# A change to a kernel

A Trainium2 kernel in raw Bass. Each change is traced through the code before it is run; then its result is given, and at the end why.

## The inputs

From the reference program:

~~~python
D_MODEL = 2048
BATCH = 1
SEQ = 256
DEPTH = 1
MIX_WIDTH = D_MODEL
GDN_WIDTH = MIX_WIDTH // 2
GDN_HEAD_DIM = 128
GDN_HEADS = GDN_WIDTH // GDN_HEAD_DIM
GDN_CHUNK = 64
CONV_WIDTH = 4
RG_WIDTH = MIX_WIDTH - GDN_WIDTH
RG_BLOCKS = 8
RG_BLOCK_DIM = RG_WIDTH // RG_BLOCKS
LRU_C = 8.0
N_GROUPS = 4
EXPERTS_PER_GROUP = 8
N_EXPERTS = N_GROUPS * EXPERTS_PER_GROUP
TOP_K = 2
EXPERT_FF = D_MODEL // 4
NORM_EPS = 1e-6
IN_COLS = 4 * GDN_WIDTH + 2 * GDN_HEADS + 2 * RG_WIDTH
kernel_name = "hymba_gdn_rglru_hmoe_block"
~~~

The reference program's inputs, by name, type and shape:

~~~text
x: float32 [1, 256, 2048]
norm_mix_w: float32 [1, 2048]
w_in: float32 [1, 2048, 6160]
gdn_conv_w: float32 [1, 4, 3072]
gdn_a_log: float32 [1, 8]
gdn_dt_bias: float32 [1, 8]
gdn_norm_w: float32 [1, 128]
rg_conv_w: float32 [1, 4, 1024]
rg_conv_b: float32 [1, 1024]
rg_w_rgate: float32 [1, 8, 128, 128]
rg_b_rgate: float32 [1, 1024]
rg_w_igate: float32 [1, 8, 128, 128]
rg_b_igate: float32 [1, 1024]
rg_lambda: float32 [1, 1024]
rg_norm_w: float32 [1, 1024]
w_out: float32 [1, 2048, 2048]
norm_ffn_w: float32 [1, 2048]
router_w_group: float32 [1, 2048, 4]
router_b_group: float32 [1, 4]
router_w_expert: float32 [1, 2048, 32]
router_b_expert: float32 [1, 32]
expert_w1: float32 [1, 32, 2048, 512]
expert_w3: float32 [1, 32, 2048, 512]
expert_w2: float32 [1, 32, 512, 2048]
norm_final_w: float32 [2048]
~~~

## The kernel

This version passes the check below. Parts that the changes do not touch are left out, as marked.

~~~python
from contextlib import ExitStack
import numpy as np
import concourse.bass as bass
from concourse import mybir
F32 = mybir.dt.float32
F32R = mybir.dt.float32r
I32 = mybir.dt.int32
BF16 = mybir.dt.bfloat16
U32 = mybir.dt.uint32
ALU = mybir.AluOpType
ACT = mybir.ActivationFunctionType
AX = mybir.AxisListType
P = 128
D = 2048
T = 256
NT = T // P
KD = D // P
NH = 8
HD = 128
TAPS = 4
GW = NH * HD
# ... lines 22 to 32 left out
EPS = 1e-6
QSCALE = float(HD) ** -0.5
# ... lines 35 to 42 left out
C_ID = 0
# ... lines 44 to 46 left out
C_ONE = C_TRI + P
# ... lines 48 to 78 left out
        self.eng, self.sem, self.base, self.n = eng, sem, 0, 0
# ... lines 80 to 94 left out
def build(nc, ins, out, slots=SLOTS):
# ... lines 96 to 98 left out
    with ExitStack() as ctx:
        def sb(name, shape, dt=F32):
            return ctx.enter_context(nc.sbuf_tensor(name, shape, dt))
        def sem(name):
            return ctx.enter_context(nc.semaphore(name))
        bank = [ctx.enter_context(nc.psum_tensor(f"bank{i}", [P, 512], F32)) for i in range(8)]
# ... lines 105 to 116 left out
        ew = sb("ew", [P, 6, 4096])
        fw = sb("fw", [P, 6 * 2048])
        hT = sb("hT", [P, KD, T])
        mixT = sb("mixT", [P, KD, T])
        cst = sb("cst", [P, C_END])
        ye = sb("ye", [P, 2, 1024])
        misc = sb("misc", [P, 2688])
# ... lines 124 to 126 left out
            def take(self, *dims):
                n = int(np.prod(dims))
                a = self.ap[:, self.at:self.at + n]
                self.at += n
                assert self.at <= self.size, (self.at, self.size)
                if len(dims) == 1:
                    return a
                names = "abcd"[:len(dims)]
                return a.rearrange(f"p ({' '.join(names)}) -> p {' '.join(names)}", **dict(zip(names, dims)))
        raw = fw[:, 0:RING * PIECE].rearrange("p (s n) -> p s n", s=RING)
        R1 = Region(ew[:, 5, :], 4096)
        R1b = Region(hT[:, :, :].rearrange("p a b -> p (a b)"), 4096)
        R2 = Region(ye[:, :, :].rearrange("p a b -> p (a b)"), 2048)
        R3 = Region(misc[:, :], 2688)
        cq = R1.take(3, T)
        th = R1.take(3, T)
        A = R1.take(2, 3, P)
        Dk = R1.take(3, P)
        vt = R1.take(NT, P)
        yv = R1.take(3, P)
        sq = R1.take(T)
        kjunk = R1.take(NT, P)
        atm = R1b.take(LEVELS, NT, P)
# ... lines 150 to 156 stand in the diff
        xc = R2.take(T)
        gg = R2.take(T)
        sz = R2.take(T)
        zr = R2.take(T)
        lru = R3.take(6, T)
        thz = R3.take(T)
        xr = R3.take(T)
        gl2 = R3.take(T)
        rgw = R3.take(2, P)
        spare = sb("spare", [P, 1024])
        R6 = Region(spare[:, :], 1024)
        prm = R6.take(NQ, NH)
        pc = R6.take(NQ)
        ph = R6.take(NQ)
        gnw = sb("gnw", [P, 1])
        mixw = sb("mixw", [P, KD])
        ffnw = sb("ffnw", [P, KD])
        sums = sb("sums", [P, NT, 4])
# ... lines 175 to 187 stand in the diff
        gb = R1b.take(3, P)
        rows_d = nc.dram_tensor("decay_rows", (16, 3 * P), F32, kind="Internal").ap()
        xn = mixT[:, :, :].rearrange("p (t k) i -> p t (k i)", t=NT)
        R0 = Region(fw[:, RING * PIECE:], 6144)
        junk = R0.take(D)
        wba = R0.take(KD, 16)
        vec = R0.take(2, P)
        bar = R0.take(12, T)
        tkn = R0.take(4, NT, 16)
        lamt = R0.take(6, NH)
        par16 = R0.take(4)
        cmask = R0.take(T)
        x2 = fw[:, 8192:12288].rearrange("p (t d) -> p t d", t=NT)
        hn_hi = [fw_r[:, D:2 * D], fw_r[:, 2 * D:3 * D]]
        hn_lo = [misc_r[:, 0:D], fw_r[:, 0:D]]
        px = fw_r[:, 6144:8192].rearrange("p (q k t) -> p q k t", q=2, k=4)
        wfin = fw[:, 0:D]
        ahead = [fw[:, 6144:8192], spare[:, :]]
        rw = cst[:, C_BIG:C_BIG + KD * 36].rearrange("p (k n) -> p k n", k=KD)
        rb = cst[:, C_BIG + KD * 36:C_BIG + KD * 36 + 36]
# ... lines 208 to 219 left out
        i8u = sb("i8u", [P, NT, 8], U32)
        nrounds = sb("nrounds", [P, 1], I32)
        ffnp = sb("ffnp", [P, KD])
        gs = sb("gs", [P, QUAD])
        tri_one = sb("tri_one", [P, 2 * P], BF16)
        ohs = sb("ohs", [P, NT, NE], BF16)[:, :, :]
        gq = sb("gq", [P, NT, 2, 3])[:, :, :, :]
        R5 = Region(ew[:, 0, :], 4096)
        ewp = [ew[:, 5, :], mixT[:, :, :].rearrange("p a b -> p (a b)"), ew[:, 3, :], ew[:, 4, :], ew[:, 2, :],
# ... lines 229 to 243 left out
        ident = cst[:, C_ID:C_ID + P]
        ones = cst[:, C_ONE:C_ONE + P]
# ... lines 246 to 291 left out
        s_ri = sem("s_ri")
# ... lines 293 to 301 left out
        s_vt = sem("s_vt")
        s_D = sem("s_D")
        s_w = sem("s_w")
        s_aq = sem("s_aq")
        s_sdk = sem("s_sdk")
        s_aa = sem("s_aa")
        s_atm = sem("s_atm")
        s_P = sem("s_P")
        s_Pc = sem("s_Pc")
        s_U = sem("s_U")
        s_T = sem("s_T")
        s_X = sem("s_X")
        s_y0m = sem("s_y0m")
        s_y0 = sem("s_y0")
        s_r1m = sem("s_r1m")
        s_r1 = sem("s_r1")
        s_y1m = sem("s_y1m")
        s_y1 = sem("s_y1")
        s_o = sem("s_o")
        s_oss = sem("s_oss")
# ... lines 322 to 332 stand in the diff
        l_dve = sem("l_dve")
        l_act = sem("l_act")
        l_pool = sem("l_pool")
        s_x2r = sem("s_x2r")
        s_x2 = sem("s_x2")
        s_ffnp = sem("s_ffnp")
        s_rw = sem("s_rw")
        s_hss = sem("s_hss")
        s_sums = sem("s_sums")
        s_rstd = sem("s_rstd")
        s_sumd = sem("s_sumd")
        s_rws = sem("s_rws")
        s_hnH = sem("s_hnH")
        s_hnL = sem("s_hnL")
        s_gsm = sem("s_gsm")
        s_gs = sem("s_gs")
        s_gq0 = sem("s_gq0")
        s_wl = sem("s_wl")
        s_x3 = sem("s_x3")
        s_h2l = sem("s_h2l")
# ... lines 353 to 396 left out
        def _(sp):
# ... lines 398 to 472 left out
            sp.wait_ge(s_mix, 2 * NH)
# ... lines 474 to 516 left out
        def _(pe):
            def mm(o, l, r, start, stop):
                return nc.tensor.matmul(o, l, r, start=start, stop=stop, skip_group_check=True)
            def tr(o, i, n=P):
                return nc.tensor.transpose(o, i, ident[0:n, 0:n])
# ... lines 522 to 538 left out
            for k in range(KD):
                l = mm(bank[4][0:16, 0:T], wba[:, k, :], hT[:, k, :], k == 0, k == KD - 1)
# ... lines 541 to 543 left out
            def project(h):
                for b in range(6):
# ... lines 546 to 550 left out
                    for k in range(KD):
                        mm(o, w[:, 0, k, :], parts[:, 0, k, :], k == 0, False)
                        mm(o, w[:, 0, k, :], parts[:, 1, k, :], False, False)
                        l = mm(o, w[:, 1, k, :], parts[:, 0, k, :], False, k == KD - 1)
# ... lines 555 to 557 left out
            def keys(h):
                pe.wait_ge(s_silu, h * 3 + 2)
                mm(bank[5][:, :], cq[:, 1, 0:P], cq[:, 0:2, :].rearrange("p b i -> p (b i)"), True, True)
                mm(bank[4][:, 0:T], cq[:, 1, P:T], cq[:, 0:2, P:T], True, True).then_inc(s_kk, 1)
            def query_sums(h):
                pe.wait_ge(s_aa, h + 1)
                pe.wait_ge(s_sq2, h + 1)
                for t in range(NT):
                    l = mm(bank[4][:, T + NT + t:T + NT + t + 1], sq[:, t * P:(t + 1) * P], ones[:, 0:1], True, True)
                l.then_inc(s_ssm, 1)
            def values(h):
                pe.wait_ge(s_aq, h + 1)
                pe.wait_ge(s_silu, h * 3 + 3)
                for t in range(NT):
                    l = tr(bank[5][:, t * P:(t + 1) * P], cq[:, 2, t * P:(t + 1) * P])
                l.then_inc(s_vT, 1)
            def gates(h):
                pe.wait_ge(s_rgw, h * 32 + 32)
                pe.wait_ge(s_rx, h + 1)
                pe.wait_ge(s_D, h + 1)
                mm(bank[6][:, 0:T], rgw[:, 0, :], xc, True, True)
                mm(bank[6][:, T:], rgw[:, 1, :], xc, True, True).then_inc(s_rgmm, 1)
            def norms(h):
                pe.wait_ge(s_on, h + 1)
# ... lines 582 to 589 stand in the diff
                    pe.wait_ge(s_atm, h * (LEVELS - 1) + lv)
                    pe.wait_ge(s_T, h * (LEVELS - 1) + lv)
                    if lv == 1:
                        query_sums(h)
                    for t in range(NT):
                        l = mm(bank[3][:, T + t * P:T + (t + 1) * P], atm[:, lv, t, :], tt[:, 0, t, :], True, True)
                    l.then_inc(s_P, 1)
                    fill(4)
                    pe.wait_ge(s_Pc, h * (LEVELS - 1) + lv)
                    if lv < LEVELS - 1:
                        pe.wait_ge(s_X, h * (LEVELS - 1) + lv)
                        for t in range(NT):
                            l = mm(bank[2][:, t * P:(t + 1) * P], tt[:, 1, t, :], pm[:, t, :], True, True)
                    if lv >= LEVELS - 2:
                        for t in range(NT):
                            l = mm(bank[2][:, T + t * P:T + (t + 1) * P], pm[:, t, :], tt[:, 1, t, :], True, True)
                    l.then_inc(s_U, 1)
                    fill(5)
# ... lines 608 to 614 stand in the diff
                if last_done:
                    pe.wait_ge(s_mix, h * 2)
                mm(bank[5][:, 0:P], tt[:, 1, 0, :], vt[:, 0, :], True, True).then_inc(s_y0m, 1)
                fill(4)
                pe.wait_ge(s_y0, h + 1)
                mm(bank[5][:, P:2 * P], A[:, 1, 1, :], yv[:, 0, :], True, True).then_inc(s_r1m, 1)
                pe.wait_ge(s_w, h + 1)
                mm(bank[7][:, 0:P], A[:, 0, 0, :], yv[:, 0, :], True, True)
                mm(bank[7][:, P:T], A[:, 0, 1, :], yv[:, 0, :], False, False)
                fill(4)
                pe.wait_ge(s_r1, h + 1)
                mm(bank[5][:, 2 * P:3 * P], tt[:, 1, 1, :], yv[:, 1, :], True, True).then_inc(s_y1m, 1)
                fill(4)
                pe.wait_ge(s_y1, h + 1)
                mm(bank[7][:, P:T], A[:, 0, 2, :], yv[:, 2, :], False, True).then_inc(s_o, 1)
# ... lines 630 to 638 stand in the diff
            pe.wait_ge(s_barow, 2)
            for q, of in enumerate((8, 9, 7)):
                for t in range(NT):
                    l = tr(bank[7][:, (q * NT + t) * 16:(q * NT + t + 1) * 16],
                           bar[0:16, of, t * P:(t + 1) * P], 16)
            l.then_inc(s_tokT, 1)
            pe.wait_ge(s_barow, 1)
            keys(0)
            gates(0)
            def body(i, first):
                steps = project(i)
                def fill(n):
                    for _ in range(n):
                        next(steps, None)
                heads(i - 1, fill, not first, i)
                square_sums(i - 1)
                keys(i)
                for _ in steps:
                    pass
                gates(i)
            body(1, True)
            with pe.Fori(2, NH) as i:
                body(i, False)
            def wo(m, o, first, last, chunks=range(4)):
                n, c = WOUT[m]
                wait_piece(NH * 6 + m)
                w = wparts[:, m % RING].rearrange("p a (k n) -> p a k n", k=4)
                for k in chunks:
                    for t in range(NT):
                        if first and k == 0 and m in (2, 4, 6):
                            pe.wait_ge(s_x2e[t], m // 2)
                        a = [px[:, q, k, t * P:(t + 1) * P] if c == 0 else parts[:, q, c * 4 + k, t * P:(t + 1) * P]
                             for q in range(2)]
                        mm(o[t][:, :], a[0], w[:, 0, k, :], first and k == 0, False)
                        mm(o[t][:, :], a[0], w[:, 1, k, :], False, False)
                        l = mm(o[t][:, :], a[1], w[:, 0, k, :], False, last and k == 3)
                        if k == 3 and t == NT - 1:
                            l.then_inc(s_proj, 1)
                        elif k == 3 and last and m < 8:
# ... lines 678 to 691 left out
            square_sums(NH - 1)
# ... lines 693 to 705 left out
            def logits(n):
# ... lines 707 to 709 left out
                for k in range(4 * n, 4 * n + 4):
                    for t in range(NT):
                        l = mm(bank[t][:, 0:NG + NE], hT[:, k, t * P:(t + 1) * P], rw[:, k, :],
# ... lines 713 to 728 left out
            def wo_last(t):
                for m in (14, 15):
# ... lines 731 to 733 left out
                    for k in range(4):
                        a = [parts[:, q, c * 4 + k, t * P:(t + 1) * P] for q in range(2)]
                        mm(bank[6 + t][:, :], a[0], w[:, 0, k, :], m == 14 and k == 0, False)
                        mm(bank[6 + t][:, :], a[0], w[:, 1, k, :], False, False)
                        l = mm(bank[6 + t][:, :], a[1], w[:, 0, k, :], False, m == 15 and k == 3)
# ... lines 739 to 748 left out
            def logits_last(t):
                pe.wait_ge(s_h2T, 4 + t)
                for k in range(12, 16):
                    l = mm(bank[t][:, 0:NG + NE], hT[:, k, t * P:(t + 1) * P], rw[:, k, :], False, k == KD - 1)
# ... lines 753 to 765 left out
            def keep_going(n):
                for _ in range(n):
                    mm(bank[4][:, 0:T], tri_one[:, 0:P], tri_one[:, 0:2 * P], True, True)
# ... lines 769 to 774 left out
            mm(bank[5][:, 0:2 * NE], tri, hot, True, False)
            mm(bank[5][:, NE:2 * NE], one, hot[:, 0:NE], False, True)
            mm(bank[5][:, 2 * NE:3 * NE], one, hot[:, 0:NE], True, False)
            mm(bank[5][:, 2 * NE:3 * NE], one, hot[:, NE:], False, True).then_inc(s_rank, 1)
# ... lines 779 to 783 left out
            def gather_group(o, g):
                for c in range(2):
                    for lo in range(2):
                        for t in range(NT):
                            k = 2 * g + c
                            l = mm(o[:, c * T:(c + 1) * T], (hn_lo if lo else hn_hi)[t][:, k * P:(k + 1) * P],
                                   pickr[:, t, :, 0:P], lo == 0 and t == 0, lo == 1 and t == NT - 1)
                l.then_inc(s_xg, 1)
            def gate_slots():
                for pair in range(2):
                    at = pair * 4
                    for to, rows, cols in ((slice(at, at + 4, 3), slice(0, P), slice(0, 3, 2)),
                                           (slice(at + 1, at + 3), slice(SLOTS, SLOTS + P), slice(0, 2))):
                        for t in range(NT):
                            l = mm(bank[7][:, to], pick[:, t, pair, rows], gq[:, t, pair, cols], t == 0, t == NT - 1)
# ... lines 799 to 823 left out
            def combine(n, pair, t):
# ... lines 825 to 829 left out
                for i in range(t * 4, t * 4 + 4):
# ... lines 831 to 836 left out
                    mm(o, w, y_hi[:, col // 2, c], True, False)
                    mm(o, w, y_lo[col // 2][:, c], False, True).then_inc(s_comb, 1)
# ... lines 839 to 853 left out
            def quad(n, q, first, last, ends=None, has_ahead=False):
                for j in range(QUAD):
                    e = pe.snap(n * QUAD + j)
                    for half in range(2):
# ... lines 858 to 863 left out
                        for k in range(KD // 2):
                            if last and j == QUAD - 1 and half == 1 and k == KD // 4:
# ... lines 866 to 869 left out
                            for which in range(2):
                                l = mm(bank[2][which * 64:which * 64 + 64, :],
# ... lines 872 to 880 left out
                    elif j == 3 and not last:
# ... lines 882 to 892 left out
                    if j == 3 and not last:
# ... lines 894 to 900 left out
                    for which in range(2):
                        pe.wait_ge(s_ew[4 + which], e * 16 + 16)
                        w2 = ewp[4 + which].rearrange("p (k n) -> p k n", n=D)
                        for i in range(2):
                            for k in range(2 * which, 2 * which + 2):
                                for side in range(2):
                                    col = (side ^ (j % 2)) * HD2 + i * 512
                                    l = mm(bank[4 + i][side * 64:side * 64 + 64, :], gT[:, k, :],
# ... lines 909 to 924 left out
        def _(act):
# ... lines 926 to 928 left out
            for t in range(NT):
                link(act.activation(junk, xn[:, t], ACT.Square, accum_out=stat[:, t:t + 1]))
            act.activation(stat[:, 2:4], stat[:, 0:2], ACT.Sqrt, scale=1.0 / D, bias=eps_c[:, 0:1]).then_inc(s_xss, 1)
            act.wait_ge(s_par, 1)
            for k2 in range(1, KD // 2, 2):
                act.wait_ge(s_xT, k2 + 1)
                for k in range(2):
                    l = act.activation(hT[:, 2 * k2 + k, :], bank[k2 % 4][:, k * T:(k + 1) * T], ACT.Copy,
                                       scale=mixw[:, 2 * k2 + k:2 * k2 + k + 1])
                l.then_inc(s_hTa, 1)
            for c in range(4):
                act.wait_ge(s_hT, c + 1)
                act.wait_ge(s_hTa, c + 1)
                act.activation(parts[:, 0, c * 4:c * 4 + 4, :], hT[:, c * 4:c * 4 + 4, :], ACT.Copy).then_inc(s_hH, 1)
            def high(g, slot, use, halves=(0, 1)):
# ... lines 944 to 946 left out
                for i in halves:
                    cols = slice(i * PIECE // 2, (i + 1) * PIECE // 2)
                    act.activation(wparts[:, slot, 0, cols], raw[:, slot, cols], ACT.Copy).then_inc(s_high, 1)
# ... lines 950 to 954 left out
            act.activation(lamt[:, 1], lamt[:, 0], ACT.Exp, scale=-1.0).then_inc(s_lex, 1)
            act.wait_ge(s_ba, 1)
            act.activation(bar[0:16, 0], bank[4][0:16, 0:T], ACT.Tanh, scale=0.5).then_inc(s_bath, 1)
            act.wait_ge(s_barow, 1)
            act.activation(bar[0:16, 3], bar[0:16, 2], ACT.Exp, scale=-1.0).then_inc(s_bath, 1)
            def evac(h, b):
                act.wait_ge(s_proj, h * 6 + b + 1)
                src = bank[b % 2][:, 0:T]
                if b == 3:
                    act.activation(thz, src, ACT.Tanh, scale=0.5)
                act.activation((th[:, 0], th[:, 1], th[:, 2], zr, xr, gg)[b], src, ACT.Copy).then_inc(s_evac, 1)
            def tanh_half(h, b):
                act.wait_ge(s_conv, h * 3 + b + 1)
                act.activation(th[:, b], cq[:, b], ACT.Tanh, scale=0.5).then_inc(s_th, 1)
            def squares(h):
                act.wait_ge(s_silu, h * 3 + 2)
                act.activation(sq, cq[:, 0, :], ACT.Square).then_inc(s_sq2, 1)
            def decays(h):
                act.wait_ge(s_gbm, h + 1)
                for q, bias in ((0, Q_NG), (1, Q_OFF), (2, Q_NG + 1)):
                    l = act.activation(Dk[:, q], gb[:, q], ACT.Exp, bias=pc[:, bias:bias + 1])
                l.then_inc(s_D, 1)
            def out_squares(h):
                act.wait_ge(s_o, h + 1)
                for t in range(NT):
                    l = act.activation(junk1, bank[7][:, t * P:(t + 1) * P], ACT.Square, accum_out=oss[:, t:t + 1])
                    link(l)
# ... lines 982 to 998 stand in the diff
                for t in range(NT):
                    l = act.activation(vt[:, t, :], bank[5][:, t * P:(t + 1) * P], ACT.Copy, scale=sdk[:, t:t + 1])
                l.then_inc(s_vt, 1)
            def gates(h):
                act.wait_ge(s_rgmm, h + 1)
                act.wait_ge(s_ph, h + 1)
                act.activation(lru[:, 0], bank[6][:, 0:T], ACT.Tanh, scale=0.5, bias=ph_bias(0)).then_inc(s_ri, 1)
                act.activation(lru[:, 1], bank[6][:, T:], ACT.Tanh, scale=0.5, bias=ph_bias(1)).then_inc(s_ri, 1)
            def gelu_square(h):
                act.wait_ge(s_evac, h * 6 + 6)
                act.activation(gl2, gg, ACT.Square, scale=GELU_C ** 0.5).then_inc(s_gsq, 1)
            def factors(h):
                act.wait_ge(s_la, h + 1)
                act.activation(lru[:, 3], lru[:, 2], ACT.Exp)
                act.activation(lru[:, 4], lru[:, 2], ACT.Exp, scale=2.0)
                act.activation(lru[:, 5], lru[:, 2], ACT.Tanh).then_inc(s_a, 1)
                act.wait_ge(s_gv, h + 1)
                act.activation(gl2, gl2, ACT.Tanh, scale=GELU_S).then_inc(s_gth, 1)
            def key_norms(h):
                act.wait_ge(s_k1, h + 1)
                act.activation(sdk[:, :], k1[:, :], ACT.Sqrt).then_inc(s_sdk, 1)
                act.wait_ge(s_m2, h + 1)
# ... lines 1021 to 1027 stand in the diff
                    act.wait_ge(s_P, h * (LEVELS - 1) + lv)
                    act.activation(pm, bank[3][:, T:].rearrange("p (t i) -> p t i", t=NT), ACT.Copy).then_inc(s_Pc, 1)
                    between(lv)
                act.wait_ge(s_y0m, h + 1)
                act.activation(yv[:, 0, :], bank[5][:, 0:P], ACT.Copy).then_inc(s_y0, 1)
                between(LEVELS)
                act.wait_ge(s_y1m, h + 1)
                act.activation(yv[:, 2, :], bank[5][:, 2 * P:3 * P], ACT.Copy).then_inc(s_y1, 1)
                between(LEVELS + 1)
            def ph_bias(i):
                return ph[:, Q_BR + i:Q_BR + i + 1]
            for b in range(6):
                evac(0, b)
                if b < 5:
                    high(b + RING, b % RING, b // RING + 2)
                if 1 <= b <= 3:
                    tanh_half(0, b - 1)
            squares(0)
            act.wait_ge(s_prm, 2)
            decays(0)
# ... lines 1048 to 1097 left out
            act.wait_ge(s_mix, 8)
            act.activation(px[:, 0], mixT[:, 0:4, :], ACT.Copy).then_inc(s_mixH, 1)
# ... lines 1100 to 1102 left out
            def mix_high():
                act.wait_ge(s_proj, NH * 6)
                for lo, hi in ((8, 12),):
                    act.activation(parts[:, 0, lo:hi, :], mixT[:, lo:hi, :], ACT.Copy).then_inc(s_mixH, 1)
            def mix_high_late():
                act.wait_ge(s_mix, 2 * NH - 2)
                for lo, hi in ((4, 7), (12, 15)):
                    act.activation(parts[:, 0, lo:hi, :], mixT[:, lo:hi, :], ACT.Copy).then_inc(s_mixH, 1)
# ... lines 1111 to 1137 left out
            act.wait_ge(s_mix, 2 * NH)
            act.activation(parts[:, 0].rearrange("p (a b) t -> p a b t", b=NH)[:, :, NH - 1, :],
                           mixT[:, :, :].rearrange("p (a b) t -> p a b t", b=NH)[:, :, NH - 1, :], ACT.Copy)\
# ... lines 1141 to 1143 left out
            def high_rows(t, lo, hi):
                act.activation(hn_hi[t].rearrange("q (k p) -> q k p", k=KD)[:, :, lo:hi],
                               x2[:, t].rearrange("q (p k) -> q k p", k=KD)[:, :, lo:hi], ACT.Copy).then_inc(s_hnH, 1)
            act.wait_ge(s_tri, 1)
            def row_squares(n, t):
                act.activation(junk3, x2[:, t, n * 512:(n + 1) * 512], ACT.Square,
                               accum_out=sums[:, t, n:n + 1]).then_inc(s_sums, 1)
                act.wait_ge(s_sums, n * NT + t + 1)
            for n in range(3):
# ... lines 1153 to 1161 left out
                for i in range(2):
                    l = act.activation(hT[:, 4 * n + 2 * i:4 * n + 2 * i + 2, :],
                                       bank[2 * n + i][:, :].rearrange("p (k i) -> p k i", k=2), ACT.Copy)
# ... lines 1165 to 1167 left out
            for t in range(NT):
# ... lines 1169 to 1171 left out
                act.activation(stat[:, 2 + t:3 + t], stat[:, t:t + 1], ACT.Sqrt, scale=1.0 / D, bias=eps_c[:, 0:1])\
# ... lines 1173 to 1176 left out
                act.activation(hT[:, 12:16, t * P:(t + 1) * P], bank[6 + t][:, :].rearrange("p (k i) -> p k i", k=4),
                               ACT.Copy).then_inc(s_h2T, 1)
            high_rows(1, 96, P)
            act.wait_ge(s_gex, 1)
            for t in range(NT):
                act.activation(le[:, t, 0:NG], lg[:, t, 0:NG], ACT.Exp, bias=gts[:, t, 0:1],
# ... lines 1183 to 1188 left out
            def gate_slots(n):
                act.wait_ge(s_gsm, n + 1)
                for side in range(2):
                    rows = slice(side * 64, side * 64 + SLOTS)
                    l = act.activation(gs[rows, :].rearrange("p (a b) -> p a b", b=2),
                                       bank[7][rows, 0:8].rearrange("p (a b) -> p a b", b=4)[:, :, 2 * side:2 * side + 2],
                                       ACT.Copy)
                l.then_inc(s_gs, 1)
            def gathered(n, banks):
                for g in (1, 3, 5, 7):
                    act.wait_ge(s_xg, n * 8 + g + 1)
                    for c in range(2):
                        l = act.activation(xT[:, 2 * g + c, :], bank[banks[g]][:, c * T:(c + 1) * T], ACT.Copy,
                                           scale=ffnp[:, 2 * g + c:2 * g + c + 1])
                    l.then_inc(s_xeA, 1)
            def quad(n, last):
                for j in range(QUAD):
# ... lines 1206 to 1209 left out
                    act.activation(hs, bank[2][:, :], ACT.Copy, scale=gs[:, j:j + 1]).then_inc(s_hs, 1)
                    act.wait_ge(s_HT, e + 1)
                    act.activation(eth, bank[3][:, :].rearrange("p (k i) -> p k i", k=FC)[:, :, 0:SLOTS],
                                   ACT.Tanh, scale=0.5).then_inc(s_eth, 1)
                    if j == 1:
                        act.wait_ge(s_placeT_mm, n + 1)
                        for pair in range(2):
                            l = act.activation(placeT[:, pair].rearrange("p v t -> p (v t)"), bank[6 + pair][:, :],
                                               ACT.Copy)
                        l.then_inc(s_placeT, 1)
                    if j == 3 and not last:
# ... lines 1221 to 1223 left out
                    for i in range(2):
# ... lines 1225 to 1228 left out
                        for side in range(2):
                            act.activation(y_hi[side * 64:side * 64 + 64, side ^ (j % 2), i * 512:(i + 1) * 512],
                                           bank[4 + i][side * 64:side * 64 + 64, :], ACT.Copy).then_inc(s_yeA, 1)
# ... lines 1232 to 1237 left out
            act.activation(stat[:, 6:7], eps_c[:, 0:1], ACT.Sqrt)
            for t in range(NT):
                act.wait_ge(s_add[t], rounds * (4 * NP))
                link(act.activation(junk2, x2[:, t], ACT.Square, accum_out=stat[:, t:t + 1]))
                act.activation(stat[:, 2 + t:3 + t], stat[:, t:t + 1], ACT.Sqrt, scale=1.0 / D,
                               bias=eps_c[:, 0:1]).then_inc(s_frt, 1)
        @block.vector
        def _(dve):
            link = Link(dve, l_dve)
            V = nc.vector
            def log1p(out_, u, tmp, x2_, r_):
                link(V.tensor_scalar(tmp, u, 2.0, None, ALU.add))
                link(V.reciprocal(r_, tmp))
# ... lines 1251 to 1256 left out
            V.memset(eps_c[:, 0:1], EPS)
            V.memset(eps_c[:, 1:2], 4 * EPS)
# ... lines 1259 to 1273 left out
            link(V.reciprocal(stat[:, 4:6], stat[:, 2:4]))
# ... lines 1275 to 1337 left out
                V.scalar_tensor_tensor(cq[:, b], th[:, b], 1.0, cq[:, b], ALU.add, ALU.mult).then_inc(s_silu, 1)
            def conv_rx(h):
                dve.wait_ge(s_evac, h * 6 + 5)
                conv_taps(h, xc, xr, "rx", s_rx)
            def silu_z(h):
                V.scalar_tensor_tensor(sz, thz, 1.0, zr, ALU.add, ALU.mult)
            def head_params(h):
                V.tensor_copy(ph[:, :], prm[:, :, h]).then_inc(s_ph, 1)
                dve.wait_ge(s_ph, h + 1)
            def gates(h):
                dve.wait_ge(s_gsq, h + 1)
                V.scalar_tensor_tensor(gl2, gl2, 1.0, gg, ALU.add, ALU.mult).then_inc(s_gv, 1)
                dve.wait_ge(s_ri, h * 2 + 2)
                V.tensor_scalar(lru[:, 2], lru[:, 0], 1.0, ph[:, Q_LAM:Q_LAM + 1], ALU.add, ALU.mult).then_inc(s_la, 1)
            def factors(h):
                dve.wait_ge(s_gth, h + 1)
                link(V.scalar_tensor_tensor(gg, gl2, 1.0, gg, ALU.add, ALU.mult))
                dve.wait_ge(s_a, h + 1)
                V.scalar_tensor_tensor(lru[:, 5], lru[:, 4], 1.0, lru[:, 5], ALU.add, ALU.mult).then_inc(s_m2, 1)
            def weights(h):
# ... lines 1358 to 1367 stand in the diff
            def invert(h):
                dve.wait_ge(s_rt, h + 1)
                V.reciprocal(fi[:, :], fr[:, :]).then_inc(s_f, 1)
            def finish(h, rgn):
# ... lines 1372 to 1380 stand in the diff
                dve.wait_ge(s_kk, h + 1)
                dve.wait_ge(s_D, h + 1)
                V.scalar_tensor_tensor(A[:, 1, 0:2, :], bank[5][:, T:].rearrange("p (t i) -> p t i", t=NT), wk[:, 0:1],
                                       Dk[:, 0:2, :], ALU.mult, ALU.mult)
                V.scalar_tensor_tensor(A[:, :, 2, :], bank[4][:, 0:T].rearrange("p (b i) -> p b i", b=2), wk[:, 1:2],
                                       Dk[:, 2:3, :].broadcast_to([P, 2, P]), ALU.mult, ALU.mult).then_inc(s_aa, 1)
                dve.wait_ge(s_aa, h + 1)
                m0 = cst[:, C_LV:C_LV + P].rearrange("p (a i) -> p a i", a=1).broadcast_to([P, NT, P])
                idb_ = ident.rearrange("p (a i) -> p a i", a=1).broadcast_to([P, NT, P])
                link(V.tensor_tensor(atm[:, 0], A[:, 1, 0:3:2, :], m0, ALU.mult))
                V.tensor_tensor(tt[:, 1], idb_, atm[:, 0], ALU.subtract).then_inc(s_X, 1)
                dve.wait_ge(s_X, h * (LEVELS - 1) + 1)
                V.transpose(tt[:, 0].rearrange("p t i -> p (t i)"), tt[:, 1].rearrange("p t i -> p (t i)"))\
                    .then_inc(s_T, 1)
                V.scalar_tensor_tensor(A[:, 0, 0:2, :], bank[5][:, 0:T].rearrange("p (t i) -> p t i", t=NT), wk[:, 0:1],
                                       Dk[:, 0:2, :], ALU.mult, ALU.mult).then_inc(s_aq, 1)
                dve.wait_ge(s_aq, h + 1)
            def query_norms(h):
                dve.wait_ge(s_ssm, h + 1)
                V.tensor_scalar(cqc[:, :], bank[4][:, T + NT:T + 2 * NT], 4.0 * HD * EPS, 16.0 * HD * EPS * EPS,
# ... lines 1401 to 1423 left out
            def recur(h):
# ... lines 1425 to 1428 left out
                V.tensor_tensor(yb, lru[:, 0], gg, ALU.mult).then_inc(s_y, 1)
            params(0)
            for b in range(3):
                conv(0, b)
                if b:
                    rest(b + 3, b)
                silu(0, b)
            dve.wait_ge(s_lex, 2)
            log1p(lamt[:, 3], lamt[:, 1], lamt[:, 4], lamt[:, 5], lamt[:, 0])
            link(V.tensor_tensor(lamt[:, 4], lamt[:, 2], lamt[:, 3], ALU.add))
            V.tensor_scalar(prm[:, Q_LAM, :], lamt[:, 4], -0.5 * 8.0, None, ALU.mult)
            rest(6, 0)
            conv_rx(0)
            rest(7, 1)
            silu_z(0)
            dve.wait_ge(s_tokT, 1)
            link(V.tensor_copy(tkn, bank[7][:, 0:P].rearrange("p (q t i) -> p q t i", q=4, t=NT)))
            V.tensor_scalar(prm[:, Q_NG:Q_NG + NT, :], tkn[:, 0, :, NH:], -1.0, None, ALU.mult)
            V.tensor_copy(prm[:, Q_OFF, :], tkn[:, 2, 0, NH:])
            V.tensor_copy(prm[:, Q_BETA:Q_BETA + NT, :], tkn[:, 1, :, 0:NH]).then_inc(s_prm, 1)
# ... lines 1449 to 1455 stand in the diff
                h = i - 1
                def between(n):
                    if n == 0:
                        gates(h)
                    elif n == 1:
                        factors(h)
                        rest(h * 6 + 8, 2)
                    elif n == 2:
                        params(i)
                        if not first:
                            invert(h - 1)
                        query_norms(h)
                        conv(i, 0)
                    elif n == 3:
                        rest(i * 6 + 3, 0)
                    elif n == 4:
                        if not first:
                            finish(h - 1, rgp[:, 0:1])
                            silu_z(h)
                        silu(i, 0)
                    elif n == 5:
                        rest(i * 6 + 4, 1)
                        conv(i, 1)
                    elif n == 6:
                        recur(h)
                        silu(i, 1)
                    elif n == 7:
                        rest(i * 6 + 5, 2)
                        conv(i, 2)
                heads(h, between)
                rest(i * 6 + 6, 0)
# ... lines 1487 to 1493 stand in the diff
            body(1, True)
            with dve.Fori(2, NH - 1) as i:
                link.enter(i - 2, PER_DVE)
                body(i, False)
                link.leave(NH - 3)
            dve.wait_ge(s_mixH, 1)
            V.tensor_tensor(px[:, 1], mixT[:, 0:4, :], px[:, 0], ALU.subtract).then_inc(s_mixL, 1)
            body(NH - 1, False)
            def rest_out(m):
                rest(NH * 6 + m, m % RING)
            def mix_rest(n, view):
                dve.wait_ge(s_mixH, n)
                V.tensor_tensor(view(parts[:, 1]), view(mixT[:, :, :]), view(parts[:, 0]), ALU.subtract)\
                    .then_inc(s_mixL, 1)
            def add_out(n, o, step):
                for t in range(NT):
                    l = V.tensor_tensor(x2[:, t, n * 512:(n + 1) * 512], x2[:, t, n * 512:(n + 1) * 512],
                                        o[t][:, :], ALU.add)
                l.then_inc(step, 1)
            def add_early(n):
# ... lines 1514 to 1520 left out
            def between(n):
# ... lines 1522 to 1525 left out
                elif n == 1:
                    factors(h)
                    rest_out(2)
                elif n == 2:
                    invert(h - 1)
                    query_norms(h)
                    add_early(0)
                elif n == 3:
                    rest_out(3)
                elif n == 4:
                    finish(h - 1, rgp[:, 0:1])
                    silu_z(h)
                    rest_out(4)
                elif n == 5:
                    recur(h)
                    add_early(1)
                elif n == 6:
                    rest_out(5)
                elif n == 7:
                    rest_out(6)
# ... lines 1546 to 1553 stand in the diff
            add_early(3)
            rest_out(9)
            finish(NH - 1, ph[:, Q_RGN:Q_RGN + 1])
            mix_rest(5, lambda a: a.rearrange("p (a b) t -> p a b t", b=NH)[:, :, NH - 1, :])
            for t in range(NT):
                dve.wait_ge(s_x2e[t], 4)
            for m in range(10, 12):
                rest_out(m)
            dve.wait_ge(s_rw, 16 * 4)
            V.tensor_tensor(rw, rw, ffnw[:, :].rearrange("p (k a) -> p k a", a=1).broadcast_to([P, KD, NG + NE]),
                            ALU.mult).then_inc(s_rws, 1)
            def low_rows(t, lo, hi):
                V.tensor_tensor(hn_lo[t].rearrange("q (k p) -> q k p", k=KD)[:, :, lo:hi],
                                x2[:, t].rearrange("q (p k) -> q k p", k=KD)[:, :, lo:hi],
                                hn_hi[t].rearrange("q (k p) -> q k p", k=KD)[:, :, lo:hi], ALU.subtract)\
                    .then_inc(s_hnL, 1)
            V.memset(lg, -3.0e38)
            V.memset(slot[:, :, NE:], 0.0)
            for n in range(3):
                dve.wait_ge(s_proj, NH * 6 + 8 + 2 * n + 2)
# ... lines 1574 to 1588 left out
            def row_rstd(t):
                dve.wait_ge(s_hss, t + 1)
                V.reciprocal(stat[:, 4 + t:5 + t], stat[:, 2 + t:3 + t]).then_inc(s_rstd, 1)
# ... lines 1592 to 1667 left out
            link(V.reciprocal(gcol[:, :, 0:1], gts[:, :, 5:6]))
# ... lines 1669 to 1696 left out
            def quad(n, q, first, last):
                b3 = bank[3][:, :].rearrange("p (k i) -> p k i", k=FC)
                for j in range(QUAD):
# ... lines 1700 to 1710 left out
                    if j == 1:
                        dve.wait_ge(s_placeT_mm, n + 1)
                        if last:
                            link(V.tensor_scalar(slot, slot, -float(CAP), None, ALU.add))
                        gates_of(0 if last else q + 1)
                        picks(0 if last else q + 1)
                    if j == 2:
                        adds(n, 0, (1,))
                    if j == 3 and not last:
# ... lines 1720 to 1737 left out
                V.memset(cnt[:, 2:3], 0.0).then_inc(s_turn, 1)
                link.leave(rounds)
            dve.wait_ge(s_wfin, 16)
            for t in range(NT):
                dve.wait_ge(s_frt, t + 1)
                link(V.reciprocal(stat[:, 4 + t:5 + t], stat[:, 2 + t:3 + t]))
                for i in range(2):
                    c = slice(i * 1024, (i + 1) * 1024)
                    V.scalar_tensor_tensor(x2[:, t, c], x2[:, t, c], stat[:, 4 + t:5 + t], wfin[:, c],
                                           ALU.mult, ALU.mult).then_inc(s_fin, 1)
        @block.gpsimd
        def _(pool):
            G = nc.gpsimd
            def heads(h):
                pool.wait_ge(s_aa, h + 1)
                for lv in range(1, LEVELS):
                    m = cst[:, C_LV + lv * P:C_LV + (lv + 1) * P].rearrange("p (a i) -> p a i", a=1)
                    G.tensor_tensor(atm[:, lv], A[:, 1, 0:3:2, :], m.broadcast_to([P, NT, P]), ALU.mult).then_inc(s_atm, 1)
            pool.wait_ge(s_cst, 16)
            big = cst[:, C_BIG:C_BIG + P].rearrange("p (a i) -> p a i", a=1).broadcast_to([P, NT, P])
# ... lines 1758 to 1773 stand in the diff
        "expert_w2", "norm_final_w"]
def kernel(**inputs):
    import numpy as _np
    import concourse.bacc as _bacc
    from concourse import mybir as _mybir
    from concourse.bass_utils import run_bass_kernel_spmd as _run
    nc = _bacc.Bacc("TRN2", target_bir_lowering=False, num_devices=1)
    arrays, args = {}, []
    for name in _INS:
        a = _np.ascontiguousarray(inputs[name])
        arrays[f"in_{name}_dram"] = a
        args.append(nc.dram_tensor(f"in_{name}_dram", a.shape, _mybir.dt.from_np(a.dtype), kind="ExternalInput").ap())
    arrays["shape_constants"] = constants()
    args.append(nc.dram_tensor("shape_constants", (P, C_END), F32, kind="ExternalInput").ap())
    res = nc.dram_tensor("out_0_dram", (1, T, D), F32, kind="ExternalOutput").ap()
    build(nc, args, res)
    r = _run(nc, [arrays], core_ids=[0])
    return r.results[0]["out_0_dram"]
~~~

## The check

Each version is built for the chip and then run in the instruction-level simulator with its race detector on. The run must end, and the outputs must be finite and agree with the reference within bounds. A version can fail by a data race, a semaphore race, a deadlock, NaN or inf, wrong values, a read of memory that it has not written, or a refusal by the build. The simulator fills memory that was never written with NaN and refuses most reads of bytes that still belong to an earlier tile.

## Change 1, to the kernel above

~~~diff
--- before.py
+++ after.py
@@ -150,7 +150,6 @@
         tt = R1b.take(2, NT, P)
         pm = R1b.take(NT, P)
         on = R1b.take(NT, P)
-        dg = R1b.take(NT, P)
         sqy = R1b.take(T)
         yb = R1b.take(T)
         junk1 = R1b.take(P)
@@ -175,13 +174,12 @@
         k1 = sb("k1", [P, NT])
         wk = sb("wk", [P, NT])
         cqc = sb("cqc", [P, NT])
-        ysum = sb("ysum", [P, NT])
+        rgp = sb("rgp", [P, 1])
         rk = sb("rk", [P, NT])
         sdk = sb("sdk", [P, NT])
         oss = sb("oss", [P, NT])
-        fr = sb("fr", [P, 4])
-        fi = sb("fi", [P, 4])
-        rgp = sb("rgp", [P, 1])
+        fr = sb("fr", [P, NT])
+        fi = sb("fi", [P, NT])
         eps_c = sb("eps_c", [P, 2])
         stat = sb("stat", [P, 8])
         rows = sb("rows", [16, 3, P])
@@ -322,11 +320,10 @@
         s_sqy = sem("s_sqy")
         s_ssy = sem("s_ssy")
         s_rt = sem("s_rt")
+        s_yr = sem("s_yr")
         s_f = sem("s_f")
         s_on = sem("s_on")
-        s_dg = sem("s_dg")
         s_oT = sem("s_oT")
-        s_rb = sem("s_rb")
         s_ph = sem("s_ph")
         s_k1 = sem("s_k1")
         s_mix = sem("s_mix")
@@ -582,8 +579,6 @@
                 for t in range(NT):
                     l = tr(bank[7][:, T + t * P:T + (t + 1) * P], on[:, t, :])
                 l.then_inc(s_oT, 1)
-                pe.wait_ge(s_dg, h + 1)
-                mm(bank[6][:, 0:T], ones, dg.rearrange("p t i -> p (t i)"), True, True).then_inc(s_rb, 1)
             def heads(h, fill, last_done, nxt):
                 fill(6)
                 for lv in range(1, LEVELS):
@@ -608,7 +603,6 @@
                     if lv == 2:
                         values(h)
                     if lv == 3 and last_done:
-                        pe.wait_ge(s_ri, h * 2 + 2)
                         norms(h - 1)
                 pe.wait_ge(s_X, h * (LEVELS - 1) + LEVELS - 1)
                 pe.wait_ge(s_vt, h + 1)
@@ -630,9 +624,7 @@
                 fill(8)
             def square_sums(h):
                 pe.wait_ge(s_sqy, h + 1)
-                for t in range(NT):
-                    l = mm(bank[4][:, T + 4 + t:T + 5 + t], sqy[:, t * P:(t + 1) * P], ones[:, 0:1], True, True)
-                l.then_inc(s_ssy, 1)
+                mm(bank[2][:, 0:T], ones, sqy, True, True).then_inc(s_ssy, 1)
             pe.wait_ge(s_hL, 4)
             for _ in project(0):
                 pass
@@ -982,17 +974,13 @@
             def roots(h):
                 act.wait_ge(s_w, h + 1)
                 for t in range(NT):
-                    act.activation(fr[:, t:t + 1], oss[:, t:t + 1], ACT.Sqrt, scale=1.0 / HD, bias=cqc[:, t:t + 1])
-                act.wait_ge(s_k1, h + 2)
-                act.activation(fr[:, 2:4], ysum[:, :], ACT.Sqrt).then_inc(s_rt, 1)
+                    l = act.activation(fr[:, t:t + 1], oss[:, t:t + 1], ACT.Sqrt, scale=1.0 / HD, bias=cqc[:, t:t + 1])
+                l.then_inc(s_rt, 1)
             def scaled(h):
                 act.wait_ge(s_f, h + 1)
                 for t in range(NT):
                     l = act.activation(on[:, t, :], bank[7][:, t * P:(t + 1) * P], ACT.Copy, scale=fi[:, t:t + 1])
                 l.then_inc(s_on, 1)
-                for t in range(NT):
-                    l = act.activation(dg[:, t, :], ident, ACT.Copy, scale=fi[:, 2 + t:3 + t])
-                l.then_inc(s_dg, 1)
             def values(h):
                 act.wait_ge(s_vT, h + 1)
                 act.wait_ge(s_sdk, h + 1)
@@ -1021,7 +1009,7 @@
                 act.activation(lru[:, 4], lru[:, 5], ACT.Sqrt, scale=-1.0).then_inc(s_mu, 1)
             def y_square(h):
                 act.wait_ge(s_y, h + 1)
-                act.activation(sqy, yb, ACT.Square, scale=0.5).then_inc(s_sqy, 1)
+                act.activation(sqy, yb, ACT.Square, scale=0.5 * QSCALE).then_inc(s_sqy, 1)
             def heads(h, between):
                 between(0)
                 for lv in range(1, LEVELS):
@@ -1358,10 +1346,8 @@
                 dve.wait_ge(s_k1, h + 1)
                 link(V.reciprocal(rk[:, :], k1[:, :]))
                 link(V.tensor_tensor(wk[:, :], rk[:, :], ph[:, Q_BETA:Q_BETA + NT], ALU.mult))
-            def norm_sums(h, last):
+            def norm_sums(h):
                 dve.wait_ge(s_kk, h + 1)
-                if last:
-                    V.tensor_scalar(ysum[:, :], bank[4][:, T + 4:T + 6], 1.0 / HD, EPS, ALU.mult, ALU.add)
                 for t, gram in enumerate((bank[5][:, T:T + P], bank[4][:, P:T])):
                     l = V.tensor_tensor_reduce(kjunk[:, t, :], gram, ident, 1.0, 4 * EPS, ALU.mult, ALU.add, k1[:, t:t + 1])
                 l.then_inc(s_k1, 1)
@@ -1372,9 +1358,8 @@
                 dve.wait_ge(s_oT, h + 1)
                 V.scalar_tensor_tensor(mixT[:, h, :], bank[7][:, T:], gnw[:, 0:1], sz, ALU.mult, ALU.mult)\
                     .then_inc(s_mix, 1)
-                dve.wait_ge(s_rb, h + 1)
-                V.scalar_tensor_tensor(mixT[:, h + NH, :], yb, rgn, bank[6][:, 0:T], ALU.mult, ALU.mult)\
-                    .then_inc(s_mix, 1)
+                dve.wait_ge(s_yr, h + 1)
+                V.scalar_tensor_tensor(mixT[:, h + NH, :], yb, rgn, sqy, ALU.mult, ALU.mult).then_inc(s_mix, 1)
                 dve.wait_ge(s_mix, h * 2 + 2)
             def system(h):
                 weights(h)
@@ -1449,7 +1434,7 @@
             dve.wait_ge(s_prm, 1)
             V.tensor_copy(pc[:, Q_NG:], prm[:, Q_NG:, 0]).then_inc(s_prm, 1)
             dve.wait_ge(s_prm, 2)
-            norm_sums(0, False)
+            norm_sums(0)
             head_params(0)
             system(0)
             def body(i, first):
@@ -1487,7 +1472,7 @@
                 silu(i, 2)
                 conv_rx(i)
                 link(V.tensor_copy(rgp[:, :], ph[:, Q_RGN:Q_RGN + 1]))
-                norm_sums(i, True)
+                norm_sums(i)
                 head_params(i)
                 system(i)
                 rest(i * 6 + 7, 1)
@@ -1546,8 +1531,6 @@
                     add_early(2)
             dve.wait_ge(s_x2r, 16)
             heads(NH - 1, between)
-            dve.wait_ge(s_ssy, NH)
-            V.tensor_scalar(ysum[:, :], bank[4][:, T + 4:T + 6], 1.0 / HD, EPS, ALU.mult, ALU.add).then_inc(s_k1, 1)
             rest_out(7)
             invert(NH - 1)
             rest_out(8)
@@ -1758,16 +1741,21 @@
             def decay_mask(h):
                 pool.wait_ge(s_gb, h * 16 + 16)
                 G.tensor_tensor(gb[:, 0:3:2, :], gb[:, 0:3:2, :], big, ALU.add).then_inc(s_gbm, 1)
+            def root(h):
+                pool.wait_ge(s_ssy, h + 1)
+                G.tensor_scalar(sqy, bank[2][:, 0:T], EPS, -0.5, ALU.add, ALU.pow).then_inc(s_yr, 1)
             decay_mask(0)
             G.tensor_copy(tri_one[:, :], cst[:, C_TRI:C_TRI + 2 * P]).then_inc(s_tri, 1)
             with pool.Fori(0, NH - 1) as i:
                 heads(i)
                 decay_mask(i + 1)
+                root(i)
             heads(NH - 1)
             for n, lo, hi in ((3, 4, 7), (4, 12, 15)):
                 pool.wait_ge(s_mixH, n)
                 G.tensor_tensor(parts[:, 1, lo:hi, :], mixT[:, lo:hi, :], parts[:, 0, lo:hi, :], ALU.subtract)\
                     .then_inc(s_mixLP, 1)
+            root(NH - 1)
 _INS = ["x", "norm_mix_w", "w_in", "gdn_conv_w", "gdn_a_log", "gdn_dt_bias", "gdn_norm_w", "rg_conv_w", "rg_conv_b",
         "rg_w_rgate", "rg_b_rgate", "rg_w_igate", "rg_b_igate", "rg_lambda", "rg_norm_w", "w_out", "norm_ffn_w",
         "router_w_group", "router_b_group", "router_w_expert", "router_b_expert", "expert_w1", "expert_w3",
~~~

### Trace

1. The diff, hunk by hunk.
   - Region R1b: `dg` (NT×P = 256 floats) is dropped; later takes shift down.
   - Small tensors: `ysum` is removed, `rgp` moves, and `fr` and `fi` shrink from [P,4] to [P,NT].
   - Semaphores: `s_yr` is added, `s_dg` and `s_rb` are removed.
   - PE `norms`: the wait on `s_dg` and the broadcast matmul into bank[6] are removed.
   - PE `heads`: the wait on `s_ri` before `norms(h - 1)` is removed.
   - PE `square_sums`: two column matmuls into bank[4] become one `ones` × `sqy` matmul into `bank[2][:, 0:T]`.
   - ACT `roots`: the `s_k1` wait and the sqrt of `ysum` are removed.
   - ACT `scaled`: the `dg` writes are removed.
   - ACT `y_square`: the scale becomes `0.5 * QSCALE`.
   - DVE `norm_sums`: the `last` argument and the `ysum` op are removed.
   - DVE `finish`: waits on `s_yr` and multiplies by `sqy` instead of bank[6].
   - DVE tail: the `s_ssy` wait, the `ysum` op and its `s_k1` increment are removed.
   - Pool: a new `root(h)` reads `bank[2][:, 0:T]` and writes `sqy`. It is called in the Fori and at the end.

2. Operand legality of the new Pool instruction. The line is `G.tensor_scalar(sqy, bank[2][:, 0:T], EPS, -0.5, ALU.add, ALU.pow).then_inc(s_yr, 1)`, with `G = nc.gpsimd`. The input is `bank[2]`, declared by `nc.psum_tensor(f"bank{i}", [P, 512], F32)`, so it is a PSUM operand on GpSimd. The Trainium skill's PSUM page states that GpSimd can neither read nor write PSUM, and that any GpSimd op with a PSUM operand fails the back end's verifier ("GPSIMD Instructions cannot access PSUM"). The name `bank` is not rebound in a printed line between its declaration and the Pool block, and no SBUF copy stands between the matmul and `root`. This instruction is emitted in the Fori for h = 0..6 and once more for h = 7. The fault is met when the kernel is built, before any schedule matters.

3. Does the Pool block already have a PSUM operand that passes? Its other printed operations are `atm`, `A`, `cst`, `gb`, `tri_one`, `parts` and `mixT`. All come from SBUF tensors or regions carved from them. The new instruction is the only Pool access to a bank in the printed lines, so nothing in the passing kernel shows such an access being accepted.

4. Values. Before, `ysum` held sum/HD + EPS with `sqy` = (0.5·yb)², then a sqrt and a reciprocal. Now `sqy` = (0.5·QSCALE·yb)² = 0.25·yb²/128, since QSCALE = 128^-0.5. `ones` transposed times `sqy` puts the sum over the 128 partitions into every output row, which is the mean. Adding EPS and raising to -0.5 gives the same reciprocal root. The layout [P, T] matches `yb`, and `rgn` is a [P,1] scalar, so the algebra agrees.

5. Bank 2 reuse on PE. `square_sums(i - 1)` follows `heads(i - 1, ...)`. In `heads`, bank[2] takes the U products, and DVE reads them for `tt`, in left-out lines. PE has waited `s_X` to `h * (LEVELS - 1) + LEVELS - 1`, which covers the last X product; the last transposed half is read under `s_T`, also left out. On the next head the first write to bank[2] is at lv = 1, after `pe.wait_ge(s_P…)`-style gates on `s_atm`, `s_T` and `s_Pc`. None of these printed waits names `s_yr`. For h = 1 lv 1, PE waits `s_atm` ≥ 1·(LEVELS-1)+1, which Pool's `heads(1)` increments after `root(0)` on the same queue. The first `s_atm` of head 1 is therefore issued after `root(0)` and follows it in Pool order. The skill's GPSIMD page says a core starts N+1 when its own share of N is done, and completion needs all cores, so a completed `atm` op implies each core has finished its earlier share of `root`. That would order the bank reuse if the read were legal.

6. `sqy` ownership. ACT writes it in `y_square(h)` after `s_y`; PE reads it, then increments `s_ssy`; Pool overwrites it after `s_ssy` ≥ h+1; DVE reads it in `finish(h)` after `s_yr` ≥ h+1. The next ACT write is `y_square(h+1)`, after `s_y` from `recur(h+1)` at n == 6, while `finish(h)` runs at n == 4 of the same body and ends with `dve.wait_ge(s_mix, h * 2 + 2)`. The order closes.

7. The removed pairs.
   - `s_dg`: its increment in `scaled` and its wait in `norms` both go.
   - `s_rb`: its increment in `norms` and its wait in `finish` both go.
   - `s_k1`: `norm_sums` increments once per head, 0..7, for 8 in total. The removed tail increment gave the ninth, which only `roots(7)`'s `act.wait_ge(s_k1, h + 2)` needed. The remaining waits, `h + 1`, reach at most 8.
   - `s_ri` before `norms`: it protected bank[6] columns 0:T, which ACT `gates` reads in `lru[:, 0]`, from the broadcast matmul. With that matmul gone, `norms` writes only bank[7].

8. Pool order at the tail. `root(NH - 1)` follows the two `parts` subtractions, which wait `s_mixH` ≥ 3 and 4. ACT's `mix_high_late` provides these after `s_mix` ≥ 2·NH - 2 = 14, which is `finish(6)`. That needs `s_yr` ≥ 7, from `root(6)` in the Fori. `finish(7)` then waits for `s_yr` ≥ 8. No cycle shows in the printed lines.

9. Space. `dg` is dropped, `ysum` goes, and `fr` and `fi` halve, so SBUF use does not grow. `fi` columns 0 and 1 are all that `scaled` still reads, and `invert` takes the whole [P,NT] pair.

10. Weighing. The arithmetic, the semaphore counts and the reuse of `sqy` and bank[2] mostly close. The PSUM input of the Pool `tensor_scalar` does not: no wait or ordering can make it legal, and it stands on every schedule. The forecast is a refusal when the kernel is built, because an operand names a memory that GpSimd cannot reach.

Verdict before the run: the build refuses it (chance of passing: 4 in 100).

### Result

The version was refused by the build.

~~~text
AssertionError: tensor_scalar on nc.gpsimd: op0=add and op1=pow must each be one of bypass, add, subtract, mult, max, min, is_equal, is_gt, is_ge, is_le, is_lt, the Pool engine's TENSOR_SCALAR op set (neuron-cc: NCC_IXCG966 "Instruction engine check failed (Pool)"; a bit-vector op pair is a Vector-engine-only form there, NCC_IBIR766). not_equal and the bit-vector ops run on nc.vector.tensor_scalar; divide, pow, mod and abs_max on neither engine's tensor_scalar
  line 1777, in kernel: build(nc, args, res)
  line 1731, in build: @block.gpsimd
  line 1752, in _: root(i)
  line 1746, in root: G.tensor_scalar(sqy, bank[2][:, 0:T], EPS, -0.5, ALU.add, ALU.pow).then_inc(s_yr, 1)
~~~

## Trying a fix

The message refuses `root(i)` because `tensor_scalar` on `nc.gpsimd` takes no `pow`; it adds that `pow` runs on neither engine's `tensor_scalar`. Change 1 introduced this operation. The trace faulted the same line for its PSUM input `bank[2]`, which GpSimd cannot reach either, so both defects must go; both calls of `root` share them. A repair has to supply 1/sqrt(mean + EPS) in `sqy` with legal operations: VectorE adds EPS while evacuating PSUM, ScalarE takes the root, VectorE the reciprocal. In `body`, the read before `norm_sums(i)` precedes the `s_X` and `s_T` increments that let PE reuse `bank[2]`. After the last head no printed wait protects `bank[2]`, and output products likely reuse it; `bank[6]`, freed by change 1, is used there.

~~~diff
--- before.py
+++ after.py
@@ -623,7 +623,7 @@
                 mm(bank[7][:, P:T], A[:, 0, 2, :], yv[:, 2, :], False, True).then_inc(s_o, 1)
                 fill(8)
-            def square_sums(h):
+            def square_sums(h, o=bank[2]):
                 pe.wait_ge(s_sqy, h + 1)
-                mm(bank[2][:, 0:T], ones, sqy, True, True).then_inc(s_ssy, 1)
+                mm(o[:, 0:T], ones, sqy, True, True).then_inc(s_ssy, 1)
             pe.wait_ge(s_hL, 4)
             for _ in project(0):
@@ -682,5 +682,5 @@
                     next(steps)
             heads(NH - 1, fill_w, True, None)
-            square_sums(NH - 1)
+            square_sums(NH - 1, bank[6])
             for _ in steps:
                 pass
@@ -975,6 +975,7 @@
                 act.wait_ge(s_w, h + 1)
                 for t in range(NT):
-                    l = act.activation(fr[:, t:t + 1], oss[:, t:t + 1], ACT.Sqrt, scale=1.0 / HD, bias=cqc[:, t:t + 1])
-                l.then_inc(s_rt, 1)
+                    act.activation(fr[:, t:t + 1], oss[:, t:t + 1], ACT.Sqrt, scale=1.0 / HD, bias=cqc[:, t:t + 1])
+                act.wait_ge(s_k1, h + 2)
+                act.activation(sqy, sqy, ACT.Sqrt).then_inc(s_rt, 1)
             def scaled(h):
                 act.wait_ge(s_f, h + 1)
@@ -1355,4 +1356,5 @@
                 dve.wait_ge(s_rt, h + 1)
                 V.reciprocal(fi[:, :], fr[:, :]).then_inc(s_f, 1)
+                V.reciprocal(sqy, sqy).then_inc(s_yr, 1)
             def finish(h, rgn):
                 dve.wait_ge(s_oT, h + 1)
@@ -1473,4 +1475,6 @@
                 conv_rx(i)
                 link(V.tensor_copy(rgp[:, :], ph[:, Q_RGN:Q_RGN + 1]))
+                dve.wait_ge(s_ssy, i)
+                V.tensor_scalar(sqy, bank[2][:, 0:T], EPS, None, ALU.add)
                 norm_sums(i)
                 head_params(i)
@@ -1532,4 +1536,6 @@
             dve.wait_ge(s_x2r, 16)
             heads(NH - 1, between)
+            dve.wait_ge(s_ssy, NH)
+            V.tensor_scalar(sqy, bank[6][:, 0:T], EPS, None, ALU.add).then_inc(s_k1, 1)
             rest_out(7)
             invert(NH - 1)
@@ -1742,7 +1748,4 @@
                 pool.wait_ge(s_gb, h * 16 + 16)
                 G.tensor_tensor(gb[:, 0:3:2, :], gb[:, 0:3:2, :], big, ALU.add).then_inc(s_gbm, 1)
-            def root(h):
-                pool.wait_ge(s_ssy, h + 1)
-                G.tensor_scalar(sqy, bank[2][:, 0:T], EPS, -0.5, ALU.add, ALU.pow).then_inc(s_yr, 1)
             decay_mask(0)
             G.tensor_copy(tri_one[:, :], cst[:, C_TRI:C_TRI + 2 * P]).then_inc(s_tri, 1)
@@ -1750,5 +1753,4 @@
                 heads(i)
                 decay_mask(i + 1)
-                root(i)
             heads(NH - 1)
             for n, lo, hi in ((3, 4, 7), (4, 12, 15)):
@@ -1756,5 +1758,4 @@
                 G.tensor_tensor(parts[:, 1, lo:hi, :], mixT[:, lo:hi, :], parts[:, 0, lo:hi, :], ALU.subtract)\
                     .then_inc(s_mixLP, 1)
-            root(NH - 1)
 _INS = ["x", "norm_mix_w", "w_in", "gdn_conv_w", "gdn_a_log", "gdn_dt_bias", "gdn_norm_w", "rg_conv_w", "rg_conv_b",
         "rg_w_rgate", "rg_b_rgate", "rg_w_igate", "rg_b_igate", "rg_lambda", "rg_norm_w", "w_out", "norm_ffn_w",
~~~

No Pool operation uses `pow` or PSUM any more, so the build fault closes. `s_k1` reaches 9 for `roots(7)`, and `s_yr` gains one per `invert`. `sqy` passes from ScalarE to PE, VectorE, ScalarE and VectorE, each handover under a wait, and `finish(h)` ends before the next square. The remaining risk lies in left-out lines: the place of `roots`, and the use of `bank[6]` or the `hT` region at the tail. A pass is more likely than not. Chance of passing: 79 in 100.

The patched version passed the check.

The run confirms that the patched version builds and agrees with the reference in the simulator; it was not run on a chip. The patch cures the fault for the check. It gives up the root on Pool, and takes back the `s_k1` wait in `roots` and the tail's `s_k1` increment that the change removed. The use of `bank[6]` at the tail rests on a guess at left-out lines, and no run tested it alone.

## Why change 1 failed

The rule that decides the case comes from the build: each op of a `tensor_scalar` on `nc.gpsimd` has to be in Pool's op set, whatever its operands. By the Trainium skill's PSUM page a PSUM input is barred there as well; whether the build would refuse it separately was not run. Before the change, ScalarE took the root of `ysum`, VectorE inverted it, and Pool had no part in it.

On a chip. The build refuses this version, so no program exists and nothing reaches a chip.

The trace in hindsight. The refusal was foreseen on the right instruction, but for another rule. Step 2 decided it by the PSUM operand; the assertion is about the ALU op. Step 4 read "raising to -0.5" only as arithmetic and did not test the op against the engine, so the reported cause was missed. The PSUM fault is real by the PSUM page, and the patched version does not have it.

Step 5 is incomplete in "gates on `s_atm`, `s_T` and `s_Pc`": `s_X` is left out, which the code also waits on before that U product. Step 6 places `recur(h+1)` at n == 6, which holds in `body`; in the tail for the last head it stands at n == 5, still after `finish` at n == 4, so its conclusion is unchanged. Step 5 leaned on left-out lines. Its argument also covers only the reuse of `bank[2]` by a next head; `root(NH - 1)` has no head after it, and step 5 does not treat the reuse there. The refusal settles only legality; the ordering and values of change 1 as written were not run.

To carry over. When a change adds a Pool `tensor_scalar`, check both ALU ops against Pool's op set as well as the memory of each operand; `pow` is refused there, and by the message on VectorE's `tensor_scalar` too, and a PSUM input on Pool is barred by the PSUM page.
